# A change to a kernel

A Trainium2 kernel in raw Bass. Each change is traced through the code before it is run; then its result is given, and at the end why.

## The inputs

From the reference program:

~~~python
D_MODEL = 1024
BATCH = 1
SEQ = 512
DEPTH = 1
HEAD_DIM = 64
DSA_HEADS = 8
DIFF_HEADS = 4
DIFF_DIM = 64
IDX_HEADS = 8
IDX_DIM = 64
TOPK_MAX = 256
D_FF = 4 * D_MODEL
ROPE_THETA = 10000.0
EPS = 1e-6
Q_BLOCK = 128
NEG = -1e30
DSA_W = DSA_HEADS * HEAD_DIM
DIFF_W = DIFF_HEADS * 2 * DIFF_DIM
MIX_W = DSA_W + DIFF_W
IN_SIZES = (DSA_W, DSA_W, DSA_W,
            IDX_HEADS * IDX_DIM, IDX_DIM, IDX_HEADS,
            DIFF_W, DIFF_W, DIFF_W)
IN_COLS = int(sum(IN_SIZES))
SPLIT_POINTS = tuple(int(v) for v in np.cumsum(IN_SIZES)[:-1])
f32 = jnp.float32
N_HEADS_ATTN = 8
N_KV_HEADS = 2
HEAD_DIM_ATTN = 64
ATTN_GROUP = N_HEADS_ATTN // N_KV_HEADS
WINDOW = 128
ATTN_BLOCK = WINDOW
N_REL_BUCKETS = 32
REL_MAX_DISTANCE = 128
N_HEADS_MLSTM = 4
HEAD_DIM_MLSTM = 128
MLSTM_CHUNK = 64
CONV_WIDTH = 5
ATTN_Q_W = N_HEADS_ATTN * HEAD_DIM_ATTN
ATTN_KV_W = N_KV_HEADS * HEAD_DIM_ATTN
MLSTM_W = N_HEADS_MLSTM * HEAD_DIM_MLSTM
MLSTM_GATE_W = 2 * 2 * N_HEADS_MLSTM
def setup_inputs(seed=0):
    out = dict(first_inputs(seed))
    for name, value in second_inputs(seed + 1).items():
        if name != "x":
            out[name + "_2"] = value
    return out
def setup_inputs(seed=0):
    import zlib
    import numpy as np
    out = dict(_drawn_inputs(seed))
    spreads = {}
    factors = {'g_post_mix': 2.721,
     'g_pre_mlp': 2.857,
     'g_post_mlp': 2.903,
     'lambda_q1': 8.0,
     'norm1_g_2': 8.0,
     'attn_q_gain_2': 8.0,
     'attn_k_gain_2': 8.0,
     'attn_sink_2': 8.0,
     'rel_bias_table_2': 2.926,
     'mlstm_conv_b_2': 64.0,
     'mlstm_out_gain_2': 8.0,
     'merge_b_2': 8.0,
     'norm2_g_2': 4.714,
     'b_router_group_2': 5.27,
     'b_router_expert_2': 7.163}
    for name, (base, spread) in spreads.items():
        noise = np.random.default_rng([zlib.crc32(name.encode()), seed]).standard_normal(out[name].shape)
        drawn = base * np.exp(spread * noise) if base else spread * noise
        out[name] = __import__('jax').numpy.asarray(drawn.astype(out[name].dtype))
    for name, factor in factors.items():
        out[name] = (out[name] * factor).astype(out[name].dtype)
    return out
~~~

## The kernel

This version passes the check below. Parts that the changes do not touch are left out, as marked.

~~~python
import math
from contextlib import ExitStack
import numpy as np
import concourse.bass as bass
from concourse import mybir
F32 = mybir.dt.float32
I32 = mybir.dt.int32
ALU = mybir.AluOpType
ACT = mybir.ActivationFunctionType
AX = mybir.AxisListType
P = 128
D = 1024
SEQ = 512
NT = SEQ // P
KT = D // P
HD = 64
D_FF = 4 * D
FT = D_FF // P
# ... lines 19 to 37 left out
def build(nc, io, out):
    ctx = ExitStack()
    with ctx:
# ... lines 41 to 44 left out
        ps = ctx.enter_context(nc.psum_tensor("ps", [P, 8, 512], F32))
        W = sb("W", [P, 6 * 4096])
        ring = [W[:, s * 4096:(s + 1) * 4096] for s in range(2)]
        R = W[:, 2 * 4096:]
        expert_w = [[W[:, (3 * s + j) * 4096:(3 * s + j + 1) * 4096] for j in range(3)] for s in (1, 0)]
        x = sb("x", [P, NT, D])
        hT = sb("hT", [P, KT, SEQ])
# ... lines 52 to 55 left out
        smb = sb("smb", [P, 4, 512])
# ... lines 57 to 82 left out
        kiT = R[:, 2048:2560]
        qdT = R[:, 2560:4608].rearrange("p (c t) -> p c t", c=4)
        kdT = R[:, 4608:6656].rearrange("p (c t) -> p c t", c=4)
        qaT = R[:, 6656:8704].rearrange("p (c t) -> p c t", c=4)
        kaT = R[:, 8704:10752].rearrange("p (c t) -> p c t", c=4)
        vd = R[:, 10752:12800].rearrange("p (i c) -> p i c", i=NT)
        va = R[:, 12800:14848].rearrange("p (i c) -> p i c", i=NT)
        uT = R[:, 0:FT * 512].rearrange("p (f t) -> p f t", f=FT)
# ... lines 91 to 96 stand in the diff
        rbuf = cbuf[:, 3072:4096].rearrange("p (s t) -> p s t", s=2)
        qkT = R[:, 0:4096].rearrange("p (c t) -> p c t", c=8)
        vext = R[:, 4096:6160].rearrange("p (i h e) -> p i h e", i=NT, h=4)
        sigT = R[:, 6160:8208].rearrange("p (c t) -> p c t", c=4)
        bias = R[:, 8208:11280].rearrange("p (h t) -> p h t", h=8)
        qT = R[:, 11280:13328].rearrange("p (c t) -> p c t", c=4)
        kdup = R[:, 13328:14352].rearrange("p (g t) -> p g t", g=2)
        va2 = R[:, 14352:14864].rearrange("p (i c) -> p i c", i=NT)
# ... lines 105 to 107 left out
        merged = cbuf[:, 0:4096].rearrange("p (c t) -> p c t", c=8)
# ... lines 109 to 195 left out
        C_WO = len(chunks)
        chunks += [cols_of(io["w_out"][0], 512 * h, 512) for h in range(2)]
        C_UP = len(chunks)
        C_DOWN = C_UP + 8
# ... lines 200 to 202 left out
        C_MERGE = C_P2 + len(chunks2)
        C_WO2 = C_MERGE + 6
        def ring_view(c, k, n):
            return ring[c % 2][:, 0:k * n].rearrange("p (k n) -> p k n", k=k)
# ... lines 207 to 214 left out
        gb_load = sem("gb_load")
        gain_load, vecs_done, vecs_taken = sem("gain_load"), sem("vecs_done"), sem("vecs_taken")
        ring_load = [sem(f"ring_load{s}") for s in range(2)]
        branch_load, gates_load = sem("branch_load"), sem("gates_load")
        up_prod, up_kept, up_read, u_out = sem("up_prod"), sem("up_kept"), sem("up_read"), sem("u_out")
        w_sums, t_sums = sem("w_sums"), sem("t_sums")
        down_prod, down_kept, down_read = sem("down_prod"), sem("down_kept"), sem("down_read")
# ... lines 222 to 224 left out
        turn_src, turn_done, turn_evac = sem("turn_src"), sem("turn_done"), sem("turn_evac")
# ... lines 226 to 234 left out
        y_done, x_ready = sem("y_done"), sem("x_ready")
# ... lines 236 to 316 left out
        for n in range(NT):
            lo, hi = max(0, n - 1), min(NT, n + 2)
# ... lines 319 to 338 left out
        MAPS = m
        chunk_done = {}
# ... lines 341 to 355 stand in the diff
        def up_bank_free(c, name):
            p = PRODUCTS.index(name)
            if p == 0:
                return up_read, 7 * (c - 1)
            if p == 1:
                return up_kept, c
            return up_read, 7 * (c - 1) + READ_BY[PRODUCTS[p - 1]]
# ... lines 363 to 368 stand in the diff
            for i in range(NT):
                sp.dma_start(x[:, i, :], io["x"][0, i * P:(i + 1) * P, :]).then_inc(x_load[i], 16)
            def load(c, src):
                if c >= 2:
                    sp.wait_ge(*chunk_done[c - 2])
                k, n = src.shape[1], src.shape[2]
                dst = kv_view(c) if c == C_GATES else ring_view(c, k, n)
                sp.dma_start(dst, src).then_inc(ring_load[c % 2], 16)
            def up_cols(at):
                return io["w_up"][0][:, at].rearrange("(k p) c -> p k c", p=P)
            row = 0
            for name, pattern in VECS:
                src = io[name][0].rearrange(pattern, p=P)
                sp.dma_start(vec_rows[row:row + src.shape[0], :], src).then_inc(gain_load, 16)
# ... lines 383 to 389 left out
            def small_in(dst, src):
                smalls.append(dst)
                sp.dma_start(dst, src, allow_slow_non_contiguous=True).then_inc(small_load, 16)
# ... lines 393 to 402 left out
            small_in(br[:, 0:NG], bcast(io["b_router_group_2"][0]))
            small_in(br[:, NG:NG + NE], bcast(io["b_router_expert_2"][0]))
# ... lines 405 to 412 stand in the diff
                     .rearrange("(k p) c -> p k c", p=P))
            for n, src in enumerate(chunks2):
                load(C_P2 + n, src)
                if C_P2 + n == C_GATES:
                    sp.dma_start(gates_view(C_GATES), cols_of(w2, GM, 16)).then_inc(gates_load, 16)
            for half in range(2):
                c = C_MERGE + 3 * half
                load(c, cols_of(w2, MG + 512 * half, 512))
                load(c + 1, cols_of(w2, MG + D + 512 * half, 512))
                c += 2
                sp.wait_ge(*chunk_done[c - 2])
# ... lines 424 to 434 left out
            sp.wait_ge(turn_evac, 40)
            for j in range(3):
                sp.dma_start(views[0][j], source[j][0]).then_inc(loads[j][0], 16)
            slot_free = {c % 2: chunk_done[c] for c in (C_WO2, C_WO2 + 1)}
            first = C_WO2 % 2
            for j in (2, first, 1 - first):
                sp.wait_ge(*(slot_free[j] if j < 2 else (u_done, 8)))
                if j == 1 - first:
                    sp.wait_ge(turn_evac, 48)
                sp.dma_start(views[1][j], source[j][1]).then_inc(loads[j][1], 16)
            with sp.Fori(0, NE // 2 - 1) as it:
                for s in range(2):
                    e = it * 2 + (2 + s)
                    for j, used in enumerate((ex["gub"], ex["gub"], ex["downb"])):
                        sp.wait_ge(used, it * 2 + (s + 1))
                        sp.dma_start(views[s][j], source[j][e]).then_inc(loads[j][s], 16)
            sp.wait_ge(job_ready, 1)
            sp.wait_ge(ex["downb"], NE)
            n = sp.value_load(njobs[0:1, 0:1], min_val=0, max_val=MAXJOBS)
            with sp.If(n > 0):
                with sp.Fori(0, n) as j:
                    which = sp.value_load(jobs[0:1, bass.ds(j, 1)], min_val=0, max_val=NE - 1)
                    sp.wait_ge(ov["free"], j + 1)
                    for q, nm_ in enumerate(("wg", "wu", "wd")):
                        sp.dma_start(views[0][q], source[q][which]).then_inc(ov[nm_], 16)
            for i in range(NT):
                sp.wait_ge(add_done, NT + i + 1)
                sp.dma_start(out[0, i * P:(i + 1) * P, :], x[:, i, :]).then_inc(out_store, 16)
            sp.wait_ge(out_store, 16 * NT)
        @block.gpsimd
        def _(pool):
# ... lines 466 to 485 left out
            pool.wait_ge(turn_evac, 8)
            pool.dma_start(gb[:, :], io["g_post_mix"].partition_broadcast(P).rearrange("p o d -> p (o d)")).then_inc(gb_load, 16)
            pool.wait_ge(x_ready, 4)
            pool.dma_start(y_dram[NE * BLK:ROWS, :].rearrange("(s j) (q c) -> s (j q) c", s=BLK, c=256),
                           cmask[0:BLK, 0:256].unsqueeze(1).broadcast_to([BLK, 4 * MAXJOBS, 256])).then_inc(y_zero, 16)
            pool.dma_start(gb[:, :], io["g_post_mlp"].partition_broadcast(P).rearrange("p o d -> p (o d)")).then_inc(gb_load, 16)
            pool.wait_ge(x_ready, 8)
# ... lines 493 to 505 left out
            pool.dma_start(gb[:, :], io["norm2_g_2"].partition_broadcast(P).rearrange("p o d -> p (o d)")).then_inc(gb_load, 16)
# ... lines 507 to 548 left out
        def _(pe):
            free_when = {}
            def take(*banks):
                for b in banks:
                    if b in free_when:
# ... lines 554 to 561 stand in the diff
                    if n in NORM:
                        pe.wait_ge(turn_src, 4 * NORM[n] + i + 1)
                    elif n == T_MIX:
                        pe.wait_ge(o_evac, 2 * i + 2)
                    else:
                        pe.wait_ge(o_evac, 2 * NT + i + 1)
                        pe.wait_ge(mnorm_done, i + 1)
                    for half in range(2):
                        b = turn_bank(n, i, half)
                        take(b)
                        for k in range(4):
                            f = (4 * half + k) * P
                            t = src[:, i, f:f + P] if src is not None else stage[:, i % 2, f:f + P]
                            ins = pe.transpose(ps[:, b, k * P:(k + 1) * P], t, ident[:, :])
                        ins.then_inc(turn_done, 1)
                        turns[0] += 1
                        free_when[b] = (turn_evac, turns[0])
            chunk_seen = [-1]
            def use_chunk(c):
                if c != chunk_seen[0]:
                    pe.wait_ge(ring_load[c % 2], 16 * (c // 2 + 1))
                    chunk_seen[0] = c
            def group(bank, wait, value):
                take(bank)
                free_when[bank] = (wait, value)
# ... lines 587 to 590 left out
            pe.wait_ge(turn_evac, 8)
            ropes = vals = 0
            for g, (kind, c, j, _) in enumerate(G1):
                bank = 4 + g % 4
                use_chunk(c)
                if kind in ("rope", "ki"):
# ... lines 597 to 599 left out
                    wv = ring_view(c, KT, 512 if kind == "rope" else 72)
# ... lines 601 to 603 left out
                elif kind == "val":
                    vals += 1
                    group(bank, val_done, vals)
                    wv = ring_view(c, KT, 512)
# ... lines 608 to 662 left out
            pe.wait_ge(rope_done, 21)
            pe.wait_ge(val_done, 8)
# ... lines 665 to 764 stand in the diff
            turn(T_N1, [0, 1])
            count = dict(conv=0, vm=0, qn=0, om=0)
# ... lines 767 to 792 left out
            for g, (kind, c, j) in enumerate(G2):
# ... lines 794 to 796 left out
                if kind in ("conv", "qnorm", "knorm", "om"):
# ... lines 798 to 806 left out
                    wv = kv_view(c) if kind == "knorm" else ring_view(c, KT, 512)
# ... lines 808 to 810 left out
                elif kind == "vm":
# ... lines 812 to 815 left out
                    pe.wait_ge(turn_evac, 24 + 2 * (j + 1))
# ... lines 817 to 897 left out
            for half in range(2):
                merge_gates(half)
                c = C_MERGE + 3 * half + 2
                pe.wait_ge(turn_evac, 40)
                use_chunk(c)
                pe.wait_ge(branch_load, 16 * (half + 1))
                for j in range(4):
# ... lines 905 to 910 left out
                                            yT[:, 4 * br_ + k, :], start=(k == 0), stop=(k == 3))
                    bo += 1
# ... lines 913 to 920 stand in the diff
            for i in range(NT):
                if i == 2:
                    turn(T_N2, [3])
                pe.wait_ge(turn_evac, 40 + 2 * (i + 1))
                for k in range(KT):
                    ins = pe.matmul(ps[:, 4, i * (NG + NE):(i + 1) * (NG + NE)], hT[:, k, i * P:(i + 1) * P],
                                    wr[:, k, :], start=(k == 0), stop=(k == KT - 1))
# ... lines 928 to 943 left out
            def turn_tokens(src, ready_sem):
# ... lines 945 to 1042 left out
        def _(act):
# ... lines 1044 to 1048 left out
            def sumsq(i, src, out_col, done, n_done):
                act.activation(ptb[:, :, :], src, ACT.Square, accum_out=out_col).then_inc(done, 1)
                act.wait_ge(done, n_done)
            def norm(n, i):
                q = 4 * NORM[n] + i
                if n == T_PRE:
                    act.wait_ge(x_load[i], 16)
                else:
                    act.wait_ge(x_ready, {T_MLP: 0, T_N1: 4, T_N2: 12}[n] + i + 1)
                sumsq(i, x[:, i, :].rearrange("p (a b) -> p a b", a=2), ss[:, q:q + 1], sumsq_done, q + 1)
                act.activation(std[:, q:q + 1], ss[:, q:q + 1], ACT.Sqrt, bias=epsc[:, 0:1], scale=1.0 / D
                               ).then_inc(std_done, 1)
# ... lines 1061 to 1067 stand in the diff
                    sumsq(i, y_mlp[:, i], ssy[:, q:q + 1], ysumsq, q + 1)
                act.activation(stdy[:, q:q + 1], ssy[:, q:q + 1], ACT.Sqrt, bias=epsc[:, 0:1], scale=1.0 / D
                               ).then_inc(ystd, 1)
            def y_norm_then(e, n):
                for a in range(NT + 1):
                    if a < NT:
                        y_norm(e, a)
                    if a >= 1:
                        norm(n, a - 1)
# ... lines 1077 to 1109 left out
            def attention(us):
# ... lines 1111 to 1121 left out
                def take_turned(un):
                    u = un["u"]
                    act.wait_ge(probT_done, u + 1)
                    if u >= 2:
                        act.wait_ge(pv_done, u - 1)
                    act.activation(ptb[:, u % 2, 0:un["w"]], ps[:, 4 + u % 2, 0:un["w"]], ACT.Copy).then_inc(pt_ready, 1)
# ... lines 1128 to 1149 left out
            y_norm_then(0, T_MLP)
            def keep(dst, bank, after, n, done):
                act.wait_ge(after, n)
                act.activation(dst, ps[:, bank, :], ACT.Copy).then_inc(done, 1)
# ... lines 1154 to 1166 stand in the diff
            def silu(c):
                act.wait_ge(conv_done, c + 1)
# ... lines 1169 to 1175 left out
            for g, (kind, _, c) in enumerate(G2):
                g += len(G1)
                bank = bank2(g)
                src = ps[:, bank, :]
                act.wait_ge(proj_done, g + 1)
                if kind == "conv":
                    act.activation(convin[:, convs, 2:514], src, ACT.Copy).then_inc(conv_in, 1)
# ... lines 1183 to 1188 left out
                elif kind in ("qnorm", "knorm"):
# ... lines 1190 to 1194 left out
                    act.activation(stage[:, 0, (qn % 2) * 512:(qn % 2) * 512 + 512], src, ACT.Square).then_inc(sq_done, 1)
# ... lines 1196 to 1212 left out
                else:
                    act.activation(sigT[:, c, :], src, ACT.Sigmoid).then_inc(sig_done, 1)
# ... lines 1215 to 1220 left out
            for r in range(8):
# ... lines 1222 to 1225 left out
                for j in range(NT):
# ... lines 1227 to 1229 left out
                    lo, hi = ((j + 1) * P, 512) if dr == 0 else (0, j * P)
# ... lines 1231 to 1256 left out
            for a in range(NT + 1):
                if a < NT:
                    norm(T_N2, a)
                if a >= 1:
                    i = a - 1
                    act.wait_ge(turn_src, 4 * NORM[T_N2] + i + 1)
# ... lines 1263 to 1304 left out
        def _(dve):
# ... lines 1306 to 1313 left out
            def take_turned(n, i):
                for half in range(2):
# ... lines 1316 to 1322 stand in the diff
                    elif n == T_BR:
                        then(dve.tensor_tensor(dst, src, bc(gcol[:, 4, 4:8], P), ALU.mult))
                        dve.tensor_tensor(dst, dst, sigT[:, :, i * P:(i + 1) * P], ALU.mult).then_inc(turn_evac, 1)
                    else:
                        gi = {T_PRE: 0, T_MIX: 1, T_MLP: 2, T_N1: 3}[n]
                        dve.tensor_tensor(dst, src, bc(gcol[:, gi, 4 * half:4 * half + 4], P), ALU.mult
                                          ).then_inc(turn_evac, 1)
            def norm_stage(n, i):
                q = 4 * NORM[n] + i
                dve.wait_ge(std_done, q + 1)
                then(dve.reciprocal(rstd[:, q:q + 1], std[:, q:q + 1]))
                if i >= 2:
                    dve.wait_ge(turn_done, 8 * n + 2 * (i - 2) + 2)
                    if n == T_N2:
                        dve.wait_ge(h_store[i % 2], 16 * (i // 2))
                if n == T_N2:
                    dve.scalar_tensor_tensor(out=stage[:, i % 2, :].rearrange("p (k q) -> p q k", k=KT),
                                             in0=x[:, i, :].rearrange("p (q k) -> p q k", k=KT), scalar=rstd[:, q:q + 1],
                                             in1=gb[:, :].rearrange("p (q k) -> p q k", k=KT),
                                             op0=ALU.mult, op1=ALU.mult).then_inc(turn_src, 1)
                else:
                    dve.tensor_scalar(stage[:, i % 2, :], x[:, i, :], rstd[:, q:q + 1], None, ALU.mult
                                      ).then_inc(turn_src, 1)
            def norm(n):
                for a in range(NT + 1):
                    if a < NT:
                        norm_stage(n, a)
                    if a >= 1:
                        take_turned(n, a - 1)
            def add_normed(e, n, i):
                q = 4 * e + i
                dve.wait_ge(ystd, q + 1)
                then(dve.reciprocal(rsty[:, q:q + 1], stdy[:, q:q + 1]))
                if i >= 2:
                    dve.wait_ge(turn_done, 8 * n + 2 * (i - 2) + 2)
                st = stage[:, i % 2, :]
                then(dve.scalar_tensor_tensor(out=st.rearrange("p (a b) -> p a b", a=2),
                                              in0=ps[:, 2 * i:2 * i + 2, :] if e == 0 else y_mlp[:, i],
                                              scalar=rsty[:, q:q + 1], in1=gb[:, :].rearrange("p (a b) -> p a b", a=2),
                                              op0=ALU.mult, op1=ALU.mult))
                dve.tensor_tensor(x[:, i, :], x[:, i, :], st, ALU.add).then_inc(x_ready, 1)
# ... lines 1364 to 1496 left out
            def epilog(e, n):
                dve.wait_ge(gb_load, 16 * (e + 1))
                for a in range(NT + 2):
                    if a < NT:
                        add_normed(e, n, a)
                    if 0 <= a - 1 < NT:
                        norm_stage(n, a - 1)
                    if 0 <= a - 2:
                        take_turned(n, a - 2)
# ... lines 1506 to 1531 stand in the diff
                half, q = n // 4, n % 4
                wv = ring_view(C_DOWN + n, KT, 512)
# ... lines 1534 to 1564 stand in the diff
            epilog(0, T_MLP)
            b11, b12, b21, b22 = (hT[:, 4 * k:4 * k + 4, 256 * t:256 * t + 256] for k in range(2) for t in range(2))
            dve.wait_ge(turn_evac, 24)
            dve.tensor_tensor(h_sum[:, 0], b12, b11, ALU.subtract).then_inc(t_sums, 1)
            dve.wait_ge(t_sums, 1)
            dve.tensor_tensor(h_sum[:, 1], b22, h_sum[:, 0], ALU.subtract).then_inc(t_sums, 1)
            dve.tensor_tensor(h_sum[:, 2], b22, b12, ALU.subtract).then_inc(t_sums, 1)
            dve.wait_ge(t_sums, 2)
            dve.tensor_tensor(h_sum[:, 3], h_sum[:, 1], b21, ALU.subtract).then_inc(t_sums, 1)
            s1, acc, both, spare = (smb[:, n, :] for n in range(4))
            def square(f, t, tmp):
                dve.scalar_tensor_tensor(out=uT[:, f:f + 2, t:t + 256], in0=wide(tmp), scalar=0.0, in1=wide(tmp),
                                         op0=ALU.max, op1=ALU.mult).then_inc(u_out, 1)
            for c in range(8):
                following = weight_sums_up(c + 1) if c < 7 else sums_down(0)
                bank = {name: ps[:, up_bank(c, name), :] for name in PRODUCTS}
                read = 7 * c
# ... lines 1582 to 1594 stand in the diff
                dve.wait_ge(up_read, read + 2)
# ... lines 1596 to 1605 stand in the diff
                dve.wait_ge(up_read, read + 4)
                square(4 * c, 256, ptb[:, 1, :])
# ... lines 1608 to 1614 stand in the diff
                dve.wait_ge(up_read, read + 7)
                square(4 * c + 2, 0, ptb[:, 0, :])
                for _ in following:
                    pass
            for n in range(8):
                half, last = n // 4, n % 4 == 3
                following = sums_down(n + 1) if n < 7 else iter(())
# ... lines 1622 to 1653 stand in the diff
            then(dve.tensor_scalar(gqk[:, 0:1], gqk[:, 0:1], HD ** -0.5, None, ALU.mult))
            dve.wait_ge(onehot_load, 32)
# ... lines 1656 to 1741 left out
            def weigh(r):
                for j in range(NT):
                    dve.wait_ge(qk_done, 4 * (r // 2) + j + 1)
                    lo, hi = (j * P, 512) if r % 2 == 0 else (0, (j + 1) * P)
                    if j == 0:
                        dve.wait_ge(wexp_done, 7 * (r + 1))
                    dve.scalar_tensor_tensor(out=E[:, r % 2, j, lo:hi], in0=ps[:, j, lo:hi], scalar=DM ** -0.5,
                                             in1=E[:, r % 2, j, lo:hi], op0=ALU.mult, op1=ALU.mult).then_inc(sw_done, 1)
# ... lines 1750 to 1796 left out
            for half in range(2):
                for j in range(4):
                    bo = 4 * half + j
                    dve.wait_ge(y_done, 8 + bo + 1)
# ... lines 1801 to 1805 left out
            def add_half(half, i):
                dve.wait_ge(y_done, 16 + 4 * half + i + 1)
                at = x[:, i, half * 512:(half + 1) * 512]
                dve.tensor_tensor(at, at, ps[:, 2 * i + half, :], ALU.add).then_inc(x_ready, 1)
            for i in range(NT):
                add_half(0, i)
            dve.wait_ge(gb_load, 48)
# ... lines 1813 to 1835 left out
            dve.tensor_tensor(r_gd, gl, bc(r_gm, NG), ALU.subtract).then_inc(r_exp, 1)
# ... lines 1837 to 1842 left out
            dve.tensor_tensor(r_dv, r_v2, r_v1, ALU.subtract).then_inc(r_exp, 1)
# ... lines 1844 to 1981 left out
def kernel(**inputs):
# ... lines 1983 to 1987 left out
    for name, a in {**given, **shape_constants()}.items():
        arrays[f"in_{name}"] = a
        io[name] = nc.dram_tensor(f"in_{name}", a.shape, mybir.dt.from_np(a.dtype), kind="ExternalInput").ap()
# ... lines 1991 to 1994 left out
~~~

## The check

Each version is built for the chip and then run in the instruction-level simulator with its race detector on. The run must end, and the outputs must be finite and agree with the reference within bounds. A version can fail by a data race, a semaphore race, a deadlock, NaN or inf, wrong values, a read of memory that it has not written, or a refusal by the build. The simulator fills memory that was never written with NaN and refuses most reads of bytes that still belong to an earlier tile.

## Change 1, to the kernel above

~~~diff
--- before.py
+++ after.py
@@ -91,6 +91,13 @@
         w_sum = cbuf[:, 0:4096].rearrange("p (s k c) -> p s k c", s=4, k=4)
         h_sum = yT[:, :, :].rearrange("p (s a) (h t) -> p s (a h) t", s=4, h=2)
         u_sum = mix[:, :, :].rearrange("p s (k t) -> p s k t", k=4)
+        late_sum = hT[:, :, :].rearrange("p (s a) (h t) -> p s (a h) t", s=4, h=2)
+        def w_sum3(n):
+            return late_sum[:, 0] if n == 6 else w_sum[:, 2]
+        def w_sum4(n):
+            return late_sum[:, 1] if n == 6 else w_sum[:, 3]
+        def u_sum3(n):
+            return late_sum[:, 2] if n == 6 else u_sum[:, 2]
         y_mlp = yT[:, :, :].rearrange("p (i a) b -> p i a b", a=2)
         idx_s = cbuf[:, 0:1536].rearrange("p (i t) -> p i t", i=3)
         dmask = cbuf[:, 1536:3072].rearrange("p (i t) -> p i t", i=3)
@@ -341,15 +348,29 @@
         for g, it_ in enumerate(G1 + G2):
             chunk_done[it_[1]] = (proj_done, g + 1)
         for half in range(2):
-            chunk_done[C_WO + half] = (y_done, 4 * (half + 1))
+            chunk_done[C_WO + half] = (y_done, 7 + half)
             for br_ in range(2):
                 chunk_done[C_MERGE + 3 * half + br_] = (proj_done, len(G1) + len(G2) + 8 * half + 4 * (br_ + 1))
             chunk_done[C_MERGE + 3 * half + 2] = (y_done, 8 + 4 * (half + 1))
             chunk_done[C_WO2 + half] = (y_done, 16 + 4 * (half + 1))
+        PRODUCTS = ("P1", "P2", "P5", "P6", "P3", "P7", "P4")
+        UP_ORDER = [(c, name) for c in range(2) for name in PRODUCTS[:2]]
+        UP_ORDER += [(c, name) for c in range(2) for name in PRODUCTS[2:]]
+        UP_ORDER += [(c, name) for c in range(2, 8) for name in PRODUCTS]
+        DOWN_ORDER = [(n, name) for n in range(6) for name in PRODUCTS]
+        DOWN_ORDER += [(n, name) for n in (6, 7) for name in PRODUCTS[:5]]
+        DOWN_ORDER += [(n, name) for name in PRODUCTS[5:] for n in (6, 7)]
+        def up_count(c, name):
+            return UP_ORDER.index((c, name)) + 1
+        def down_count(n, name):
+            return DOWN_ORDER.index((n, name)) + 1
+        def up_view(c):
+            if c < 2:
+                return R[:, 4096 * (3 - c):4096 * (4 - c)].rearrange("p (k n) -> p k n", k=KT)
+            return ring_view(C_UP + c, KT, 512)
         for q in range(8):
-            chunk_done[C_UP + q] = (up_prod, 7 * (q + 1))
-            chunk_done[C_DOWN + q] = (down_prod, 7 * (q + 1))
-        PRODUCTS = ("P1", "P2", "P5", "P6", "P3", "P7", "P4")
+            chunk_done[C_UP + q] = (up_prod, up_count(q, "P4"))
+            chunk_done[C_DOWN + q] = (down_prod, down_count(q, "P4"))
         READ_BY = dict(P2=1, P6=2, P3=4, P7=5, P5=6, P4=7)
         def up_bank(c, name):
             return (4 + 7 * c + PRODUCTS.index(name)) % 8
@@ -363,6 +384,10 @@
         DOWN_BANK = dict(P1=4, P2=5, P5=6, P6=7, P3=0, P7=1, P4=2)
         T_PRE, T_MIX, T_MLP, T_N1, T_BR, T_N2 = range(6)
         NORM = {T_PRE: 0, T_MLP: 1, T_N1: 2, T_N2: 3}
+        def turn_bank(n, i, half):
+            if n == T_MLP and i == NT - 1:
+                return half
+            return (2 * i + half) % (8 if n == T_MIX else 4)
         block = ctx.enter_context(nc.Block())
         @block.sync
         def _(sp):
@@ -405,8 +430,14 @@
             assert len(smalls) == N_SMALL, len(smalls)
             for c in range(2, C_UP):
                 load(c, chunks[c])
-            for n in range(8):
-                load(C_UP + n, up_cols(slice(n * 512, (n + 1) * 512)))
+            for n in range(2):
+                sp.wait_ge(y_done, n + 1)
+                sp.dma_start(up_view(n), up_cols(slice(n * 512, (n + 1) * 512))).then_inc(ring_load[n], 16)
+            for n in range(2, 8):
+                if n < 4:
+                    sp.wait_ge(ring_load[n % 2], 16 * ((C_UP + n) // 2))
+                sp.wait_ge(*chunk_done[C_WO + n - 2 if n < 4 else C_UP + n - 2])
+                sp.dma_start(up_view(n), up_cols(slice(n * 512, (n + 1) * 512))).then_inc(ring_load[n % 2], 16)
             for n in range(8):
                 half, q = n // 4, n % 4
                 load(C_DOWN + n, io["w_down"][0][q * 1024:(q + 1) * 1024, half * 512:(half + 1) * 512]
@@ -554,8 +585,6 @@
                         pe.wait_ge(*free_when.pop(b))
             pe.wait_ge(const_ready, 1)
             turns = [0]
-            def turn_bank(n, i, half):
-                return (2 * i + half) % (8 if n == T_MIX else 4)
             def turn(n, tiles=range(NT)):
                 for i in tiles:
                     src = (mix if n in (T_MIX, T_BR) else None)
@@ -665,100 +694,108 @@
             attention(ALL1)
             turn(T_MIX, [0, 1, 2])
             ydone = [0]
-            def token_out(c0, nchunk, lhs, when, n, evacs=None):
+            def token_group(c, lhs, i, half):
+                use_chunk(c)
+                bank = 2 * i + half
+                take(bank)
+                for k in range(8):
+                    ins = pe.matmul(ps[:, bank, :], lhs[:, k, i * P:(i + 1) * P], ring_view(c, KT, 512)[:, k, :],
+                                    start=(k == 0), stop=(k == 7))
+                ydone[0] += 1
+                ins.then_inc(y_done, 1)
+            for i in range(NT):
+                pe.wait_ge(turn_evac, 8 + 2 * (i + 1))
                 for half in range(2):
-                    for q in range(nchunk):
-                        c = c0 + half * nchunk + q
-                        use_chunk(c)
-                        for i in range(NT):
-                            bank = 2 * i + half
-                            if evacs and half == 0 and q == 0:
-                                if i == 1:
-                                    turn(T_MIX, [3])
-                                pe.wait_ge(turn_evac, evacs + 2 * (i + 1))
-                            if q == 0:
-                                take(bank)
-                            for k in range(8):
-                                ins = pe.matmul(ps[:, bank, :], lhs(8 * q + k, i), ring_view(c, KT, 512)[:, k, :],
-                                                start=(q == 0 and k == 0), stop=(q == nchunk - 1 and k == 7))
-                            if q == nchunk - 1:
-                                ydone[0] += 1
-                                ins.then_inc(y_done, 1)
-                                free_when[bank] = when(i, half)
-                                if half == 1 and i >= 2:
-                                    turn(n, [i - 2])
-            token_out(C_WO, 1, lambda k, i: hT[:, k, i * P:(i + 1) * P], lambda i, half: (x_ready, i + 1), T_MLP, evacs=8)
-            def up_chunk(c):
-                wv = ring_view(C_UP + c, KT, 512)
-                def product(name, lhs, rhs, between=()):
-                    bank = up_bank(c, name)
-                    if bank in free_when:
-                        take(bank)
-                    else:
-                        pe.wait_ge(*up_bank_free(c, name))
-                    for j in range(2):
-                        for k in range(4):
-                            ins = pe.matmul(ps[:, bank, 256 * j:256 * j + 256], lhs[:, k, j * P:(j + 1) * P], rhs[:, k, :],
-                                            start=(j == 0 and k == 0), stop=(j == 1 and k == 3))
-                        if len(between) > j:
-                            turn(T_MLP, [between[j]])
-                    ins.then_inc(up_prod, 1)
+                    token_group(C_WO + half, hT, i, half)
+                    free_when[2 * i + half] = (x_ready, i + 1)
+                    if i == 0 and half == 0:
+                        turn(T_MIX, [3])
+                if i:
+                    turn(T_MLP, [i - 1])
+            def up_product(c, name, lhs, rhs):
+                bank = up_bank(c, name)
                 use_chunk(C_UP + c)
-                if c == 0:
-                    pe.wait_ge(turn_evac, 20)
-                product("P1", wv[:, 0:4, 0:256], hT[:, 0:4, 0:256], (2, 3) if c == 0 else ())
-                product("P2", wv[:, 4:8, 0:256], hT[:, 4:8, 0:256])
+                if bank in free_when:
+                    take(bank)
+                else:
+                    pe.wait_ge(*up_bank_free(c, name))
+                for j in range(2):
+                    for k in range(4):
+                        ins = pe.matmul(ps[:, bank, 256 * j:256 * j + 256], lhs[:, k, j * P:(j + 1) * P], rhs[:, k, :],
+                                        start=(j == 0 and k == 0), stop=(j == 1 and k == 3))
+                ins.then_inc(up_prod, 1)
+            def up_first(c):
+                wv = up_view(c)
+                up_product(c, "P1", wv[:, 0:4, 0:256], hT[:, 0:4, 0:256])
+                up_product(c, "P2", wv[:, 4:8, 0:256], hT[:, 4:8, 0:256])
+            def up_rest(c):
+                wv = up_view(c)
                 pe.wait_ge(w_sums, 4 * c + 1)
                 pe.wait_ge(t_sums, 1)
-                product("P5", w_sum[:, 0], h_sum[:, 0])
+                up_product(c, "P5", w_sum[:, 0], h_sum[:, 0])
                 pe.wait_ge(w_sums, 4 * c + 2)
                 pe.wait_ge(t_sums, 2)
-                product("P6", w_sum[:, 1], h_sum[:, 1])
+                up_product(c, "P6", w_sum[:, 1], h_sum[:, 1])
                 pe.wait_ge(w_sums, 4 * c + 3)
-                product("P3", w_sum[:, 3], hT[:, 4:8, 256:512])
+                up_product(c, "P3", w_sum[:, 3], hT[:, 4:8, 256:512])
                 pe.wait_ge(w_sums, 4 * c + 4)
                 pe.wait_ge(t_sums, 3)
-                product("P7", w_sum[:, 2], h_sum[:, 2])
+                up_product(c, "P7", w_sum[:, 2], h_sum[:, 2])
                 pe.wait_ge(t_sums, 4)
-                product("P4", wv[:, 4:8, 256:512], h_sum[:, 3])
-            for c in range(8):
-                up_chunk(c)
-            def down_chunk(n):
+                up_product(c, "P4", wv[:, 4:8, 256:512], h_sum[:, 3])
+            pe.wait_ge(turn_evac, 20)
+            up_first(0)
+            up_first(1)
+            turn(T_MLP, [3])
+            pe.wait_ge(turn_evac, 24)
+            up_rest(0)
+            up_rest(1)
+            for c in range(2, 8):
+                up_first(c)
+                up_rest(c)
+            def down_product(n, name, lhs, rhs):
+                bank, q = DOWN_BANK[name], n % 4
+                if n == 0:
+                    pe.wait_ge(*up_bank_free(8, name))
+                elif n == 4:
+                    pe.wait_ge(*((down_kept, 1) if name == "P1" else (down_read, READ_BY[name])))
+                for t in range(2):
+                    for k in range(4):
+                        ins = pe.matmul(ps[:, bank, 256 * t:256 * t + 256], lhs[:, k, t * P:(t + 1) * P], rhs[:, k, :],
+                                        start=(q == 0 and t == 0 and k == 0),
+                                        stop=(q == 3 and t == 1 and k == 3))
+                ins.then_inc(down_prod, 1)
+            def down_lower(n):
                 half, q = n // 4, n % 4
                 wv = ring_view(C_DOWN + n, KT, 512)
                 lo, hi = slice(8 * q, 8 * q + 4), slice(8 * q + 4, 8 * q + 8)
-                def product(name, lhs, rhs):
-                    bank = DOWN_BANK[name]
-                    if n == 0:
-                        pe.wait_ge(*up_bank_free(8, name))
-                    elif n == 4:
-                        pe.wait_ge(*((down_kept, 1) if name == "P1" else (down_read, READ_BY[name])))
-                    for t in range(2):
-                        for k in range(4):
-                            ins = pe.matmul(ps[:, bank, 256 * t:256 * t + 256], lhs[:, k, t * P:(t + 1) * P], rhs[:, k, :],
-                                            start=(q == 0 and t == 0 and k == 0),
-                                            stop=(q == 3 and t == 1 and k == 3))
-                    ins.then_inc(down_prod, 1)
                 use_chunk(C_DOWN + n)
                 if half == 0:
                     pe.wait_ge(u_out, 8 * (q + 1))
-                product("P1", uT[:, lo, 0:256], wv[:, 0:4, 0:256])
-                product("P2", uT[:, hi, 0:256], wv[:, 4:8, 0:256])
+                down_product(n, "P1", uT[:, lo, 0:256], wv[:, 0:4, 0:256])
+                down_product(n, "P2", uT[:, hi, 0:256], wv[:, 4:8, 0:256])
                 pe.wait_ge(w_sums, 32 + 4 * n + 1)
                 pe.wait_ge(t_sums, 4 + 4 * n + 1)
-                product("P5", u_sum[:, 0], w_sum[:, 0])
+                down_product(n, "P5", u_sum[:, 0], w_sum[:, 0])
                 pe.wait_ge(w_sums, 32 + 4 * n + 2)
                 pe.wait_ge(t_sums, 4 + 4 * n + 2)
-                product("P6", u_sum[:, 1], w_sum[:, 1])
+                down_product(n, "P6", u_sum[:, 1], w_sum[:, 1])
                 pe.wait_ge(t_sums, 4 + 4 * n + 3)
-                product("P3", u_sum[:, 3], wv[:, 4:8, 256:512])
+                down_product(n, "P3", u_sum[:, 3], wv[:, 4:8, 256:512])
+            def down_p7(n):
                 pe.wait_ge(w_sums, 32 + 4 * n + 3)
                 pe.wait_ge(t_sums, 4 + 4 * n + 4)
-                product("P7", u_sum[:, 2], w_sum[:, 2])
+                down_product(n, "P7", u_sum3(n), w_sum3(n))
+            def down_p4(n):
                 pe.wait_ge(w_sums, 32 + 4 * n + 4)
-                product("P4", uT[:, hi, 256:512], w_sum[:, 3])
-            for n in range(8):
-                down_chunk(n)
+                down_product(n, "P4", uT[:, 8 * (n % 4) + 4:8 * (n % 4) + 8, 256:512], w_sum4(n))
+            for n in range(6):
+                down_lower(n)
+                down_p7(n)
+                down_p4(n)
+            for part in (down_lower, down_p7, down_p4):
+                for n in (6, 7):
+                    part(n)
             for name in PRODUCTS:
                 free_when[DOWN_BANK[name]] = (down_kept, 2) if name == "P1" else (down_read, 7 + READ_BY[name])
             free_when[3] = (up_read, 56)
@@ -913,8 +950,12 @@
                     ins.then_inc(y_done, 1)
                 ydone[0] += 4
             pe.wait_ge(u_done, 8)
-            token_out(C_WO2, 1, lambda k, i: merged[:, k, i * P:(i + 1) * P],
-                      lambda i, half: (x_ready, 8 + 4 * half + i + 1), T_N2)
+            for half in range(2):
+                for i in range(NT):
+                    token_group(C_WO2 + half, merged, i, half)
+                    free_when[2 * i + half] = (x_ready, 8 + 4 * half + i + 1)
+                    if half == 1 and i >= 2:
+                        turn(T_N2, [i - 2])
             turn(T_N2, [2])
             pe.wait_ge(wr_load, 32)
             take(4, 5, 6, 7)
@@ -1061,7 +1102,7 @@
             def y_norm(e, i):
                 q = 4 * e + i
                 if e == 0:
-                    act.wait_ge(y_done, 4 + i + 1)
+                    act.wait_ge(y_done, 2 * i + 2)
                     sumsq(i, ps[:, 2 * i:2 * i + 2, :], ssy[:, q:q + 1], ysumsq, q + 1)
                 else:
                     act.wait_ge(down_read, 11 if i < 2 else 14)
@@ -1154,13 +1195,17 @@
             for c in range(8):
                 if c:
                     act.wait_ge(up_read, 7 * (c - 1) + 2)
-                keep(smb[:, 0, :], up_bank(c, "P1"), up_prod, 7 * c + 1, up_kept)
+                keep(smb[:, 0, :], up_bank(c, "P1"), up_prod, up_count(c, "P1"), up_kept)
             act.wait_ge(up_read, 51)
             for half in range(2):
                 if half:
                     act.wait_ge(down_read, 2)
-                keep(smb[:, 0, :], DOWN_BANK["P1"], down_prod, 28 * half + 22, down_kept)
-            y_norm_then(1, T_N1)
+                keep(smb[:, 0, :], DOWN_BANK["P1"], down_prod, down_count(4 * half + 3, "P1"), down_kept)
+            for a in (0, 2):
+                for i in (a, a + 1):
+                    y_norm(1, i)
+                for i in (a, a + 1):
+                    norm(T_N1, i)
             act.dma_start(onehot, io["bucket_onehot"]).then_inc(onehot_load, 16)
             act.dma_start(wmask, io["window_mask"]).then_inc(onehot_load, 16)
             convs = qn = 0
@@ -1316,7 +1361,7 @@
                     g = turned[0]
                     turned[0] += 1
                     dve.wait_ge(turn_done, g + 1)
-                    src = ps[:, (2 * i + half) % (8 if n == T_MIX else 4), :].rearrange("p (k t) -> p k t", k=4)
+                    src = ps[:, turn_bank(n, i, half), :].rearrange("p (k t) -> p k t", k=4)
                     dst = (yT if n == T_BR else hT)[:, 4 * half:4 * half + 4, i * P:(i + 1) * P]
                     if n == T_N2 or (n == T_BR and half == 0):
                         dve.tensor_copy(dst, src).then_inc(turn_evac, 1)
@@ -1506,26 +1551,25 @@
             def wide(v):
                 return v.rearrange("p (a b) -> p a b", a=2)
             def weight_sums_up(c):
-                wv = ring_view(C_UP + c, KT, 512)
+                wv = up_view(c)
                 a11, a12, a21, a22 = (wv[:, 4 * k:4 * k + 4, 256 * n:256 * n + 256] for n in range(2) for k in range(2))
                 dve.wait_ge(ring_load[(C_UP + c) % 2], 16 * ((C_UP + c) // 2 + 1))
-                used = 7 * (c - 1)
                 if c:
-                    dve.wait_ge(up_prod, used + 3)
+                    dve.wait_ge(up_prod, up_count(c - 1, "P5"))
                 dve.tensor_tensor(w_sum[:, 0], a21, a22, ALU.add).then_inc(w_sums, 1)
                 yield
                 if c:
-                    dve.wait_ge(up_prod, used + 4)
+                    dve.wait_ge(up_prod, up_count(c - 1, "P6"))
                 dve.wait_ge(w_sums, 4 * c + 1)
                 dve.tensor_tensor(w_sum[:, 1], w_sum[:, 0], a11, ALU.subtract).then_inc(w_sums, 1)
                 yield
                 if c:
-                    dve.wait_ge(up_prod, used + 5)
+                    dve.wait_ge(up_prod, up_count(c - 1, "P3"))
                 dve.wait_ge(w_sums, 4 * c + 2)
                 dve.tensor_tensor(w_sum[:, 3], a12, w_sum[:, 1], ALU.subtract).then_inc(w_sums, 1)
                 yield
                 if c:
-                    dve.wait_ge(up_prod, used + 6)
+                    dve.wait_ge(up_prod, up_count(c - 1, "P7"))
                 dve.tensor_tensor(w_sum[:, 2], a11, a21, ALU.subtract).then_inc(w_sums, 1)
                 yield
             def sums_down(n):
@@ -1534,31 +1578,34 @@
                 b11, b12, b21, b22 = (wv[:, 4 * k:4 * k + 4, 256 * c:256 * c + 256] for k in range(2) for c in range(2))
                 a11, a12, a21, a22 = (uT[:, 8 * q + 4 * k:8 * q + 4 * k + 4, 256 * t:256 * t + 256]
                                       for t in range(2) for k in range(2))
-                prod, used = (down_prod, 7 * (n - 1)) if n else (up_prod, 49)
+                def used(name):
+                    return (down_prod, down_count(n - 1, name)) if n else (up_prod, up_count(7, name))
                 w0, t0 = 32 + 4 * n, 4 + 4 * n
                 dve.wait_ge(ring_load[(C_DOWN + n) % 2], 16 * ((C_DOWN + n) // 2 + 1))
-                dve.wait_ge(prod, used + 3)
+                dve.wait_ge(*used("P5"))
                 dve.tensor_tensor(w_sum[:, 0], b12, b11, ALU.subtract).then_inc(w_sums, 1)
                 dve.wait_ge(u_out, 8 * (q + 1))
                 dve.tensor_tensor(u_sum[:, 0], a21, a22, ALU.add).then_inc(t_sums, 1)
                 yield
-                dve.wait_ge(prod, used + 4)
+                dve.wait_ge(*used("P6"))
                 dve.wait_ge(w_sums, w0 + 1)
                 dve.tensor_tensor(w_sum[:, 1], b22, w_sum[:, 0], ALU.subtract).then_inc(w_sums, 1)
                 dve.wait_ge(t_sums, t0 + 1)
                 dve.tensor_tensor(u_sum[:, 1], u_sum[:, 0], a11, ALU.subtract).then_inc(t_sums, 1)
                 yield
-                dve.wait_ge(prod, used + 5)
+                dve.wait_ge(*used("P3"))
                 dve.wait_ge(t_sums, t0 + 2)
                 dve.tensor_tensor(u_sum[:, 3], a12, u_sum[:, 1], ALU.subtract).then_inc(t_sums, 1)
                 yield
-                dve.wait_ge(prod, used + 6)
-                dve.tensor_tensor(w_sum[:, 2], b22, b12, ALU.subtract).then_inc(w_sums, 1)
-                dve.tensor_tensor(u_sum[:, 2], a11, a21, ALU.subtract).then_inc(t_sums, 1)
+                if n < 6:
+                    dve.wait_ge(*used("P7"))
+                dve.tensor_tensor(w_sum3(n), b22, b12, ALU.subtract).then_inc(w_sums, 1)
+                dve.tensor_tensor(u_sum3(n), a11, a21, ALU.subtract).then_inc(t_sums, 1)
                 yield
-                dve.wait_ge(prod, used + 7)
+                if n < 6:
+                    dve.wait_ge(*used("P4"))
                 dve.wait_ge(w_sums, w0 + 2)
-                dve.tensor_tensor(w_sum[:, 3], w_sum[:, 1], b21, ALU.subtract).then_inc(w_sums, 1)
+                dve.tensor_tensor(w_sum4(n), w_sum[:, 1], b21, ALU.subtract).then_inc(w_sums, 1)
                 yield
             for _ in weight_sums_up(0):
                 pass
@@ -1582,13 +1629,13 @@
                 if c:
                     dve.wait_ge(u_out, 4 * c)
                 dve.wait_ge(up_kept, c + 1)
-                dve.wait_ge(up_prod, read + 2)
+                dve.wait_ge(up_prod, up_count(c, "P2"))
                 dve.tensor_tensor(ptb[:, 0, :], s1, bank["P2"], ALU.add).then_inc(up_read, 1)
                 if c < 7:
                     next(following)
                 dve.wait_ge(up_read, read + 1)
                 square(4 * c, 0, ptb[:, 0, :])
-                dve.wait_ge(up_prod, read + 4)
+                dve.wait_ge(up_prod, up_count(c, "P6"))
                 dve.tensor_tensor(acc, s1, bank["P6"], ALU.add).then_inc(up_read, 1)
                 if c < 7:
                     next(following)
@@ -1596,10 +1643,10 @@
                 dve.tensor_tensor(both, acc, bank["P5"], ALU.add).then_inc(up_read, 1)
                 if c < 7:
                     next(following)
-                dve.wait_ge(up_prod, read + 5)
+                dve.wait_ge(up_prod, up_count(c, "P3"))
                 dve.wait_ge(up_read, read + 3)
                 dve.tensor_tensor(ptb[:, 1, :], both, bank["P3"], ALU.add).then_inc(up_read, 1)
-                dve.wait_ge(up_prod, read + 6)
+                dve.wait_ge(up_prod, up_count(c, "P7"))
                 dve.tensor_tensor(acc, acc, bank["P7"], ALU.add).then_inc(up_read, 1)
                 if c < 7:
                     next(following)
@@ -1608,7 +1655,7 @@
                 dve.wait_ge(up_read, read + 5)
                 dve.tensor_tensor(spare, acc, bank["P5"], ALU.add).then_inc(up_read, 1)
                 dve.wait_ge(u_out, 4 * c + 1)
-                dve.wait_ge(up_prod, read + 7)
+                dve.wait_ge(up_prod, up_count(c, "P4"))
                 dve.tensor_tensor(ptb[:, 0, :], acc, bank["P4"], ALU.subtract).then_inc(up_read, 1)
                 dve.wait_ge(up_read, read + 6)
                 square(4 * c + 2, 256, spare)
@@ -1622,32 +1669,44 @@
                 read = 7 * half
                 col_ = [y_mlp[:, 2 * t:2 * t + 2, half, 256 * c:256 * c + 256] for t in range(2) for c in range(2)]
                 if last:
-                    dve.wait_ge(down_prod, 7 * n + 2)
+                    dve.wait_ge(down_prod, down_count(n, "P2"))
                     dve.wait_ge(down_kept, half + 1)
                     dve.tensor_tensor(col_[0], wide(s1), wide(ps[:, DOWN_BANK["P2"], :]), ALU.add).then_inc(down_read, 1)
                 next(following, None)
                 if last:
-                    dve.wait_ge(down_prod, 7 * n + 4)
+                    dve.wait_ge(down_prod, down_count(n, "P6"))
                     dve.tensor_tensor(acc, s1, ps[:, DOWN_BANK["P6"], :], ALU.add).then_inc(down_read, 1)
                     dve.wait_ge(down_read, read + 2)
                     dve.tensor_tensor(both, acc, ps[:, DOWN_BANK["P5"], :], ALU.add).then_inc(down_read, 1)
                 next(following, None)
                 if last:
-                    dve.wait_ge(down_prod, 7 * n + 5)
+                    dve.wait_ge(down_prod, down_count(n, "P3"))
                     dve.wait_ge(down_read, read + 3)
                     dve.tensor_tensor(col_[1], wide(both), wide(ps[:, DOWN_BANK["P3"], :]), ALU.add).then_inc(down_read, 1)
                 next(following, None)
+                if n == 7:
+                    dve.wait_ge(gb_load, 32)
+                    for i in range(2):
+                        add_normed(1, T_N1, i)
+                    for i in range(2):
+                        norm_stage(T_N1, i)
                 if last:
-                    dve.wait_ge(down_prod, 7 * n + 6)
+                    dve.wait_ge(down_prod, down_count(n, "P7"))
                     dve.tensor_tensor(acc, acc, ps[:, DOWN_BANK["P7"], :], ALU.add).then_inc(down_read, 1)
                     dve.wait_ge(down_read, read + 5)
                     dve.tensor_tensor(col_[3], wide(acc), wide(ps[:, DOWN_BANK["P5"], :]), ALU.add).then_inc(down_read, 1)
                 next(following, None)
                 if last:
-                    dve.wait_ge(down_prod, 7 * n + 7)
+                    dve.wait_ge(down_prod, down_count(n, "P4"))
                     dve.tensor_tensor(col_[2], wide(acc), wide(ps[:, DOWN_BANK["P4"], :]), ALU.subtract).then_inc(down_read, 1)
                 next(following, None)
-            epilog(1, T_N1)
+            for i in range(2):
+                take_turned(T_N1, i)
+            for i in range(2, NT):
+                add_normed(1, T_N1, i)
+                norm_stage(T_N1, i)
+            for i in range(2, NT):
+                take_turned(T_N1, i)
             dve.memset(vext[:, :, :, DM:DM + 1], 1.0).then_inc(vone_done, 1)
             for a in (0, 514):
                 dve.memset(convin[:, :, a:a + 2], 0.0)
~~~

### Trace

1. Diff in order.
   - Views: `late_sum` on `hT`; `w_sum3`, `w_sum4`, `u_sum3` switch to it for n == 6.
   - `chunk_done[C_WO + half]` is y_done 7/8. `UP_ORDER`, `DOWN_ORDER` and count helpers are added. `up_view(0/1)` lies in `R`.
   - `turn_bank` sends T_MLP tile 3 to banks 0,1.
   - SP: loads of up chunks 0,1 go into `R`, later ones have explicit waits.
   - PE: w_out is token-major; both first halves of up chunks 0,1 precede turn 3; P7/P4 of down chunks 6,7 come last; WO2 uses `token_group`.
   - ACT: y_norm waits, keep counts, pairwise norms.
   - DVE: counts, dropped waits for n ≥ 6, an early epilogue inside n == 7.

2. w_out counts. Groups run (0,0)=1, (0,1)=2, ..., (3,0)=7, (3,1)=8. C_WO is last read at 7 and C_WO+1 at 8, as `7 + half` says. ACT's `2 * i + 2` is the second half of tile i. These agree.

3. Does the interleaved w_out deadlock? PE issues y_done 1, T_MIX 3, then y_done 2, 3, 4, then T_MLP 0. T_MLP 0 needs turn_src 5, hence ACT norm(0), which follows y_norm(1) (y_done 4, already issued). DVE does add 0, add 1, stage 0, then add 2 (turn_done 18 = T_MLP 0; ystd 3 = y_done 6). PE's T_MLP 1 follows y_done 6, and add 3 waits turn_done 20, T_MLP 1. T_MLP 2 follows y_done 8. No cycle. Take order stays T_MIX 0..3, then T_MLP 0..3.

4. Does evacuating T_MLP i into `hT` clobber input of w_out? Group i reads only tokens of tile i, and turn i comes after both its groups on PE, where matmuls complete in program order. Safe.

5. Banks. T_MLP 0: 0,1; 1: 2,3; 2: 0,1; 3: 0,1, with `take` waiting for the previous evacuation. DVE reads through the same `turn_bank`. Up chunk 0 P1, P2 use 4,5 (free at x_ready 3). Chunk 1 P1 uses (4+7)%8=3, last used by T_MLP 1, so `take(3)` waits for its evacuation. Chunk 1 P2 uses bank 4, holding chunk 0's P1: `return up_kept, c` gives up_kept 1. ACT reaches that after all T_MLP norms, none of which needs T_MLP 3 to be turned. Then T_MLP 3, then chunk 0 P5..P4 on 6,7,0,1,2, all popped from `free_when`. Chunk 1's rest: P5 on 5 (up_read 1), P6 on 6 (6), P3 on 7 (2), P7 on 0 (4), P4 on 1 (5). Each value names the right reader. Chunk 2 P1 on 2 waits up_read 7.

6. Up counts: (0,P1)=1, (0,P2)=2, (1,P1)=3, (1,P2)=4, (0,P5)=5 ... (0,P4)=9, (1,P5)=10 ... (1,P4)=14, (2,P1)=15, (7,P4)=56. ACT's second keep waits up_read 2, after both reads of s1, then up_prod 3. DVE's c=0 trip fetches sums for chunk 1 behind 5, 6, 7, 8, each the last reader of the overwritten w_sum part. PE needs w_sums 1..4 for chunk 0, made before the epilogue. t_sums needs turn_evac 24, and turn 3 precedes `up_rest(0)`. Progress holds.

7. Loads. Eight input chunks (3+1+1+3) give C_WO=8, C_UP=10, assuming the unseen list follows the 72-column form. Up 0 lifts ring_load[0] from 80 to 96, after y_done 1, which implies PE saw 80. Up 1 likewise follows y_done 2 and chunk 9. n=2 waits 16*(12//2)=96, then y_done 7, and goes to 112 as `use_chunk(12)` wants; n=3 is similar. Can PE's repeated wait for 80 be met by different increments? It was already met before up 0 was issued, so a later addition cannot change it. DVE's wait for 96 cannot be met by n=2, which is issued only after 96.

8. `up_view(0)` is R 12288..16384, `up_view(1)` is R 8192..12288. The printed occupants (kaT, vd, va and part of qaT) are attention operands read by PE, whose attention precedes y_done 1. The phase-1 use of R past 14848 is in left-out lines, if any. Do squares overwrite the views early? uT rows 16..23 are written at c=4,5 and rows 24..31 at c=6,7; DVE first waits for up_prod beyond 14, so both chunks have been consumed. Closed for printed users.

9. w_sum in `cbuf` is now written after y_done 1 rather than 4. DVE must already have taken T_MIX 3, because the old wait (y_done 4) needed turn_evac 16 from that same DVE stream. So attention is finished in DVE's order.

10. Down counts: n ≤ 5 end at 42; n=6 lower 43..47; n=7 lower 48..52; P7 53,54; P4 55,56. The PE loop over `(down_lower, down_p7, down_p4)` issues exactly this. ACT's keep waits 48 for (7,P1). Accumulation starts at q == 0 and stops at n=7, which is still last in each bank.

11. Dropped waits. sums_down(6) writes `late_sum` 0,1,2 in hT; up products are finished since DVE saw down_prod ≥ 40. sums_down(7) writes w_sum 2,3 and u_sum 2 after waiting 47; their last readers were P7(5)=41 and P4(5)=42, since n=6 uses hT. u_sum 3 and w_sum 0,1 keep their waits (45, 46, 47). Shapes are [P,4,256] on both sides. T_N1 evacuation into hT follows turn_done, after P4(7) on PE, so P7(6) and P4(6) have read late_sum.

12. Reload of ring slot 0 waits 55; the last ring reads of n=6, P3 and the DVE sums, are earlier. Slot 1 waits 56.

13. Early epilogue. At n=7 DVE has issued down_read 11, the P3 read, before `add_normed(1, T_N1, i)`; ACT's y_norm(0,1) waits 11. Rows of tokens 0..255 are complete in y_mlp: n=3 for half 0, col_[0] and col_[1] for half 1. ACT order y0,y1,n0,n1 matches DVE add0,add1,stage0,stage1. `gb_load` 32 is retained. acc is in smb while these helpers use stage, so it survives; ACT's ptb scratch has no DVE user by now.

14. PE's T_N1 0 takes banks 0,1 (down_read 11, 12), T_N1 1 takes 2,3 (14, up_read 56). DVE reaches 14 before `take_turned`. add 2 waits turn_done 26, add 3 28; ACT y2,y3 wait 14 before n2,n3. The later T_N1 2,3 turns stand in left-out lines, but DVE's work before their takes needs only turn_done 28. No cycle is visible.

15. WO2 keeps half-major order, its counts 16+4*(half+1), `free_when` values and the interleaved T_N2 turns.

16. Weighing: no printed line fails. The riskiest access is the DMA of up chunk 0 into R while attention winds down; `sp.wait_ge(y_done, n + 1)` closes it for all printed users. Residual risk lies in unseen users of R's tail. The forecast is a pass.

Verdict before the run: it passes the check (chance of passing: 83 in 100).

### Result

The version passed the check.

## Why change 1 passed

A near version deadlocked:

~~~text
DeadlockException: Deadlock detected!
simulate(): machine quiescent with 48 timeline(s) still parked — deadlock:
  core 0 I-172: parked on SemWait { wait: SyncWait { sync_type: semaphore, id: 130, ant_name: Some("turn_evac"), wait_mode: sem_ge_imm, wait_value: Some(48), wait_reg: None }, receive_overhead_ns: 0 }
  core 0 I-335: parked on SemWait { wait: SyncWait { sync_type: semaphore, id: 210, ant_name: Some("ids_ready"), wait_mode: sem_ge_imm, wait_value: Some(1), wait_reg: None }, receive_overhead_ns: 8 }
[cut]
~~~

From that version to this one:

~~~diff
--- before.py
+++ after.py
@@ -957,4 +957,5 @@
                     if half == 1 and i >= 2:
                         turn(T_N2, [i - 2])
+            turn(T_N2, [2])
             pe.wait_ge(wr_load, 32)
             take(4, 5, 6, 7)
~~~

The rebuilt `C_WO2` block puts `turn(T_N2, [i - 2])` in a loop over four tiles with `half == 1 and i >= 2`, so it issues only tiles 0 and 1. Tile 3 comes from `if i == 2: turn(T_N2, [3])` in the router loop. The context line `turn(T_N2, [2])` supplies tile 2.

The near version lacks just that line. Each `turn` of a tile adds two to `turn_done`, and DVE's evacuations add two to `turn_evac`. Six turns of four tiles make 48; without tile 2 `turn_done` stops at 46. By the code, tile 3's transposes then meet DVE's count for tile 2 (45 and 46), `turn_evac` reaches 46, and DVE waits for `turn_done` 47. PE at i == 3 waits for `pe.wait_ge(turn_evac, 40 + 2 * (i + 1))`, which is 48; SP's last expert weight load before its `Fori` loop waits for 48 too.

The message shows one waiter on `turn_evac` 48; whether it is PE or SP is not named. The `ids_ready` waiter is likely downstream, its lines being left out. The rule, a count that no remaining increment can reach, comes from the code and the message.

On a chip. No chip run of this version is shown, and a pass in the simulator leaves that open.

The trace in hindsight. The forecast was right. Steps 3, 5, 6, 10 and 11 carry the pass: the T_MLP chain, the banks of up chunk 1, up counts 5 to 14, down counts 43 to 56 and the waits dropped for n >= 6 all recount. Step 15 is thin: it says the block keeps its "interleaved T_N2 turns" but never totals them, and so passes over the line on which the near version deadlocked. Step 7 assumed `C_UP` is 10 from an unseen list; steps 8, 9 and 14 also leaned on left-out lines. The pass settles these doubts for the check, including users of `R` past 14848.

To carry over. When a shared loop that also issues transposes is split into separate loops, list which tiles each site turns and check that the total increments reach the largest value waited for, here `turn_evac` 48.
